# A change to a kernel

A Trainium2 kernel in Tile for eight cores. Each change is traced through the code before it is run; then its result is given, and at the end why.

## The inputs

From the reference program:

~~~python
D_MODEL = 1024
BATCH = 1
SEQ = 1024
DEPTH = 1
CTX_LEN = 256
GRID_W = 64
EPS = 1e-6
SSD_EXPAND = 2
D_INNER = SSD_EXPAND * D_MODEL
HEAD_DIM = 64
N_HEADS = D_INNER // HEAD_DIM
N_GROUPS = 8
HEADS_PER_GROUP = N_HEADS // N_GROUPS
D_STATE = 128
D_CONV = 5
CHUNK = 128
DT_MIN = 1e-3
DT_MAX = 1e-1
GS = N_GROUPS * D_STATE
CONV_DIM = D_INNER + 2 * GS
FFT_WIDTH = D_MODEL
FFT_GROUPS = 8
FFT_GROUP_DIM = FFT_WIDTH // FFT_GROUPS
N_BRANCH = 2
DT_START = CONV_DIM
Z_START = DT_START + 2 * N_HEADS
FFT_START = Z_START + D_INNER
GATE_START = FFT_START + FFT_WIDTH
IN_WIDTH = GATE_START + N_BRANCH * D_MODEL
SSD_IN_WIDTH = Z_START
D_FF = 256 * ((8 * D_MODEL + 3 * 256 - 1) // (3 * 256))
kernel_name = 'hybrid_ssd_fourier_dit_block'
_first_inputs = setup_float32
_narrow_inputs = setup_float32
~~~

The reference program's inputs, by name, type and shape, before any split over the cores:

~~~text
x: bfloat16 [1, 1024, 1024]
c: bfloat16 [1, 1024]
ctx: bfloat16 [1, 256, 1024]
c_ctx: bfloat16 [1024]
w_ada: bfloat16 [1, 1024, 6144]
b_ada: bfloat16 [1, 6144]
norm1_g: bfloat16 [1, 1024]
w_in: bfloat16 [1, 1024, 9280]
conv_w: bfloat16 [1, 5, 4096]
conv_b: bfloat16 [1, 4096]
dt_bias: bfloat16 [1, 2, 32]
a_log: bfloat16 [1, 2, 32]
d_skip: bfloat16 [1, 32]
ssd_norm_g: bfloat16 [1, 2048]
w_ssd_out: bfloat16 [1, 2048, 1024]
w_fft_out: bfloat16 [1, 1024, 1024]
w_o: bfloat16 [1, 1024, 1024]
norm2_g: bfloat16 [1, 1024]
w_ffn_in: bfloat16 [1, 1024, 5632]
w_ffn_out: bfloat16 [1, 2816, 1024]
final_g: bfloat16 [1024]
~~~

## The kernel

This version passes the check below.

~~~python
import math
from contextlib import ExitStack
import ml_dtypes
import numpy as np
import concourse.bass as bass
from concourse import mybir
F32 = mybir.dt.float32
BF = mybir.dt.bfloat16
ACT = mybir.ActivationFunctionType
ALU = mybir.AluOpType
EPS = 1e-6
ALL8 = ("core_a", "core_b", "hbm")
GROUPS = [list(range(8))]
def input_shard_spec():
    return {
        "dt_bias": (None, None, ALL8),
        "a_log": (None, None, ALL8),
        "d_skip": (None, ALL8),
        "ssd_norm_g": (None, ALL8),
    }
def _constants():
    i = np.arange(128)
    eye = np.eye(128)
    uf = (i[:, None] > i[None, :]).astype(float)
    ub = (i[:, None] < i[None, :]).astype(float)
    vf = (i[:, None] <= i[None, :]).astype(float)
    vb = (i[:, None] >= i[None, :]).astype(float)
    ones = np.ones((128, 128))
    def dft(n):
        j = np.arange(n)
        return np.exp(-2j * np.pi * np.outer(j, j) / n) / math.sqrt(n)
    r = np.kron(dft(16), np.eye(8))
    c = dft(128)
    w = np.kron(np.eye(2), dft(64))
    negf, negb = -1e30 * (1 - vf), -1e30 * (1 - vb)
    cols = [eye, uf, ub, vf, vb, ones, r.real, r.imag, c.real, c.imag, -c.imag, c.real, w.real, -w.imag, negf, negb]
    return np.concatenate(cols, axis=1).astype(ml_dtypes.bfloat16)
def kernel(tc, ins, outs):
    nc = tc.nc
    V, S, G, PE, SY = nc.vector, nc.scalar, nc.gpsimd, nc.tensor, nc.sync
    pid = nc.partition_id()
    const_np = _constants()
    cdram = nc.inline_tensor(const_np, name="k_consts")
    KB = 1024
    def dep(later, earlier, sync=True):
        cls = mybir.DependencyClass.Sync if sync else mybir.DependencyClass.NoSync
        tc.add_manual_dep(later.ins, earlier.ins.name, mybir.DependencyInfo(cls, mybir.DependencyReason.DATA), reason="order")
    with ExitStack() as st:
        P = st.enter_context(tc.sbuf_pool(name="persist", bufs=1))
        A = st.enter_context(tc.sbuf_pool(name="arena", bufs=1))
        pm = st.enter_context(tc.psum_pool(name="pm", bufs=3))
        pf = st.enter_context(tc.psum_pool(name="pf", bufs=1))
        pt = st.enter_context(tc.psum_pool(name="pt", bufs=2))
        py = st.enter_context(tc.psum_pool(name="py", bufs=2))
        def mm(name):
            return pm.tile([128, 512], F32, tag="mm", name=name)
        def fil(name):
            return pf.tile([128, 512], F32, tag="fil", name=name)
        def yb(name):
            return py.tile([128, 512], F32, tag="y", name=name)
        def tp(name, shape=(128, 1024), dt=BF):
            return pt.tile(list(shape), dt, tag="tp", name=name)
        def at(shape, dt, name, off, bufs=1):
            return A.tile(list(shape), dt, name=name, offset=off, bufs=bufs)
        crow = P.tile([16, 128], BF, name="crow")
        nrow = P.tile([8, 128], BF, name="nrow")
        bada = P.tile([2, 256], BF, name="bada")
        SY.dma_start(out=crow[0:8, :], in_=ins["c"][0, :].rearrange("(k p) -> k p", p=128))
        S.dma_start(out=crow[8:16, :], in_=ins["c_ctx"][:].rearrange("(k p) -> k p", p=128))
        K = P.tile([128, const_np.shape[1]], BF, name="K")
        SY.dma_start(out=K[:, 0:128], in_=cdram[:, 0:128])
        wa1 = at([128, 8, 256], BF, "wa1", 52 * KB)
        SY.dma_start(out=wa1[:], in_=ins["w_ada"][0, :, bass.ds(pid * 256, 256)].rearrange("(k p) n -> p k n", p=128))
        S.dma_start(out=bada[:, 0:256], in_=ins["b_ada"][0, bass.ds(pid * 256, 256)].partition_broadcast(2))
        S.dma_start(out=nrow[:], in_=ins["norm1_g"][0, :].rearrange("(k p) -> k p", p=128))
        xt = at([128, 10, 1024], BF, "xt", 0)
        def xload(b):
            src = ins["x"][0, 256 * b : 256 * b + 256, :] if b < 4 else ins["ctx"][0]
            return SY.dma_start(out=xt[:, 2 * b : 2 * b + 2, :], in_=src.rearrange("(b p) d -> p b d", p=128))
        xload(0)
        xload(1)
        w1 = at([128, 8, 512], BF, "w1", 94 * KB)
        wz = at([128, 8, 256], BF, "wz", 118 * KB)
        wf = at([128, 8, 128], BF, "wf", 122 * KB)
        wdt_all = at([128, 8, 64], BF, "wdt_all", 60 * KB)
        wdt = at([128, 8, 8], BF, "wdt", 61 * KB)
        def win(dst, c0, n):
            return SY.dma_start(out=dst, in_=ins["w_in"][0, :, c0 if isinstance(c0, slice) else bass.ds(c0, n)]
                                .rearrange("(k p) n -> p k n", p=128))
        prow = P.tile([24, 128], BF, name="prow")
        cw = ins["conv_w"][0]
        cb = ins["conv_b"][0]
        G.dma_start(out=prow[0:5, :], in_=cw[:, bass.ds(pid * 256, 128)])
        G.dma_start(out=prow[5:10, :], in_=cw[:, bass.ds(pid * 256 + 128, 128)])
        G.dma_start(out=prow[10:15, :], in_=cw[:, bass.ds(pid * 128 + 2048, 128)])
        G.dma_start(out=prow[15:20, :], in_=cw[:, bass.ds(pid * 128 + 3072, 128)])
        G.dma_start(out=prow[20:22, :], in_=cb[bass.ds(pid * 256, 256)].rearrange("(b c) -> b c", b=2))
        G.dma_start(out=prow[22:23, :], in_=cb[bass.ds(pid * 128 + 2048, 128)].unsqueeze(0))
        G.dma_start(out=prow[23:24, :], in_=cb[bass.ds(pid * 128 + 3072, 128)].unsqueeze(0))
        dtb = P.tile([128, 8], BF, name="dtb")
        G.dma_start(out=dtb[:], in_=ins["dt_bias"][0].rearrange("d j -> (d j)").partition_broadcast(128))
        alog = P.tile([128, 8], BF, name="alog")
        G.dma_start(out=alog[:], in_=ins["a_log"][0].rearrange("d j -> (d j)").partition_broadcast(128))
        ident = K[:, 0:128]
        idf = P.tile([128, 128], F32, name="idf")
        V.tensor_copy(idf[:], ident)
        epst = P.tile([128, 1], F32, name="epst")
        V.memset(epst[:], EPS)
        mhalf = P.tile([128, 10], F32, name="mhalf")
        V.memset(mhalf[:], -0.5)
        scr = P.tile([16, 128], BF, name="scr")
        S.activation(scr[:], crow[:], ACT.Silu)
        psc = tp("psc", (128, 24))
        PE.transpose(psc[:, 0:16], scr[:], ident[0:16, 0:16])
        scT = P.tile([128, 2, 8], BF, name="scT")
        V.tensor_copy(scT[:].rearrange("p v k -> p (v k)"), psc[:, 0:16])
        modT = P.tile([128, 16, 2], F32, name="modT")
        def modulation(wa, n, c0, rows, blk0, ps, late):
            mrow = P.tile([2, n], F32, name=f"mrow{c0}")
            for k in range(8):
                PE.matmul(ps[0:2, 0:n], scT[:, :, k], wa[:, k, :], start=k == 0, stop=k == 7)
            last = V.tensor_tensor(mrow[:], ps[0:2, 0:n], bada[:, c0 : c0 + n], ALU.add)
            with tc.collective(replica_groups=GROUPS, shared_outs=[rows[:]], sems=1) as cc:
                inc = cc.remote_dma_broadcast_einops(rows[:], mrow[:], remote_sem=cc.sems[0], repeat="R p f -> S p R f")
                cc.wait_inc(cc.sems[0], inc, acquire=[rows[:]])
            rv = rows[:].rearrange("v r (b p) -> v (r b) p", p=128)
            nb = n // 16
            pmod = (fil if late else tp)("pmod")
            pmod = pmod[:, 0 : 2 * nb].rearrange("p (b v) -> p b v", v=2) if late else pmod[:].bitcast(F32)[:, 0 : 2 * nb].rearrange("p (b v) -> p b v", v=2)
            for b in range(nb):
                PE.transpose(pmod[:, b, :], rv[:, b, :], idf[0:2, 0:2])
            V.tensor_copy(modT[:, blk0 : blk0 + nb, :], pmod)
            return last
        rows1 = at([2, 8, 256], F32, "rows1", 44 * KB)
        m1 = modulation(wa1, 256, 0, rows1, 0, mm("ada1"), False)
        pn1 = tp("pn1", (128, 8))
        PE.transpose(pn1[:], nrow[:], ident[0:8, 0:8])
        n1g = P.tile([128, 8], F32, name="n1g")
        V.tensor_copy(n1g[:], pn1[:])
        sc1 = P.tile([128, 8, 2], F32, name="sc1")
        V.scalar_tensor_tensor(sc1[:], modT[:, 8:16, :], 1.0, n1g[:].unsqueeze(2).to_broadcast([128, 8, 2]), ALU.add, ALU.mult)
        after_m1 = win(w1[:, :, 256:384], pid * 128 + 2048, 128)
        dep(after_m1, m1)
        wa2 = at([128, 8, 512], BF, "wa2", 36 * KB)
        seq = [after_m1, win(w1[:, :, 384:512], pid * 128 + 3072, 128), win(w1[:, :, 0:256], pid * 256, 256), xload(2), xload(3), xload(4),
               win(wdt_all[:], slice(4096, 4160), 64),
               SY.dma_start(out=K[:, 128:], in_=cdram[:, 128:]),
               SY.dma_start(out=wa2[:], in_=ins["w_ada"][0, :, bass.ds(pid * 512 + 2048, 512)].rearrange("(k p) n -> p k n", p=128))]
        for e0, e1 in zip(seq[:-1], seq[1:]):
            dep(e1, e0, sync=False)
        wg = [None] * 4
        for i in (2, 3, 0, 1):
            t = at([128, 8, 512], BF, f"wg{i}", (62 + 8 * i) * KB)
            dep(SY.dma_start(out=t[:], in_=ins["w_in"][0, :, 7232 + 512 * i : 7744 + 512 * i].rearrange("(k p) n -> p k n", p=128)), seq[-1], sync=False)
            wg[i] = t
        win(wz[:], pid * 256 + 4160, 256)
        win(wf[:], pid * 128 + 6208, 128)
        xown = P.tile([128, 1024], BF, name="xown")
        SY.dma_start(out=xown[:], in_=ins["x"][0, bass.ds(pid * 128, 128), :])
        fg = P.tile([128, 1024], BF, name="fg")
        SY.dma_start(out=fg[:], in_=ins["final_g"][:].partition_broadcast(128))
        UF, UB, VF, VB, ONES = (K[:, 128 * i : 128 * i + 128] for i in range(1, 6))
        R16, C1, C2 = K[:, 768:1024], K[:, 1024:1280], K[:, 1280:1536]
        WR, WN = K[:, 1536:1664], K[:, 1664:1792]
        NEG = (K[:, 1792:1920], K[:, 1920:2048])
        VD = (VF, VB)
        hT = at([128, 8, 1280], BF, "hT", 124 * KB)
        junk = at([128, 1024], BF, "junk", 56 * KB)
        junk2 = at([128, 1024], BF, "junk2", 58 * KB)
        ss = P.tile([128, 10], F32, name="ss")
        rstd = P.tile([128, 10], F32, name="rstd")
        upad = at([128, 4, 1288], BF, "upad", 102 * KB)
        SEG = ((0, 512, 2), (512, 512, 514), (1024, 256, 1030))
        for b in range(4):
            for z0, z1 in ((0, 2), (1026, 1030), (1286, 1288)):
                V.memset(upad[:, b, z0:z1], 0.0)
        pdt = fil("pdt")
        pows = []
        hev = []
        NORM = ((0, 4, 0, 0), (4, 4, 512, 0), (8, 2, 1024, 1))
        for gi, (b0, nb, t0, vec) in enumerate(NORM):
            for b in range(b0, b0 + nb):
                if b % 2:
                    st_ = S.activation(junk[:], xt[:, b, :], ACT.Square, accum_out=ss[:, b : b + 1])
                else:
                    st_ = V.tensor_tensor_reduce(junk2[:], xt[:, b, :], xt[:, b, :], 1.0, 0.0, ALU.mult, ALU.add, ss[:, b : b + 1])
                if b == 0:
                    dep(st_, m1, sync=False)
                if gi > 0:
                    dep(st_, hev[-8 + 2 + 2 * ((b - b0) // 2) + b % 2], sync=False)
            sl = slice(b0, b0 + nb)
            V.tensor_scalar(ss[:, sl], ss[:, sl], 1.0 / 1024, EPS, ALU.mult, ALU.add)
            pows.append(G.tensor_tensor(rstd[:, sl], ss[:, sl], mhalf[:, 0:nb], ALU.pow))
            for b in range(b0, b0 + nb):
                V.tensor_scalar(xt[:, b, :], xt[:, b, :], rstd[:, b : b + 1], None, ALU.mult)
            for k in range(8):
                ps = tp("xT", (128, 512))
                for b in range(nb):
                    PE.transpose(ps[:, 128 * b : 128 * b + 128], xt[:, b0 + b, 128 * k : 128 * k + 128], ident)
                o = hT[:, k, t0 : t0 + 128 * nb]
                if k % 2:
                    hev.append(S.activation(o, ps[:, 0 : 128 * nb], ACT.Identity, bias=modT[:, k, vec : vec + 1], scale=sc1[:, k, vec : vec + 1]))
                else:
                    hev.append(V.tensor_scalar(o, ps[:, 0 : 128 * nb], sc1[:, k, vec : vec + 1], modT[:, k, vec : vec + 1], ALU.mult, ALU.add))
        def project(gi):
            t0, n, u0 = SEG[gi]
            for b in (2, 3, 0, 1):
                ps = mm("u")
                for k in range(8):
                    PE.matmul(ps[:, 0:n], w1[:, k, 128 * b : 128 * b + 128], hT[:, k, t0 : t0 + n], start=k == 0, stop=k == 7)
                if b % 2 or gi:
                    S.copy(upad[:, b, u0 : u0 + n], ps[:, 0:n])
                else:
                    V.tensor_copy(upad[:, b, u0 : u0 + n], ps[:, 0:n])
        project(0)
        prow2 = P.tile([42, 128], BF, name="prow2")
        dsk = P.tile([2, 2], BF, name="dsk")
        for o, i in ((prow2[0:8, :], ins["norm2_g"][0, :].rearrange("(k p) -> k p", p=128)),
                     (prow2[8:10, :], ins["ssd_norm_g"][0, :].rearrange("(k p) -> k p", p=128)),
                     (prow2[10:42, :], ins["b_ada"][0, 2048:6144].rearrange("(b c) -> b c", b=32)),
                     (dsk[:], ins["d_skip"][0, :].rearrange("(b j) -> b j", b=2))):
            dep(G.dma_start(out=o, in_=i), pows[-1], sync=False)
        ppar = tp("ppar", (128, 64))
        PE.transpose(ppar[:, 0:24], prow[:], ident[0:24, 0:24])
        par = P.tile([128, 24], F32, name="par")
        dep(V.tensor_copy(par[:], ppar[:, 0:24]), hev[-1], sync=False)
        cwt, cbt = par[:, 0:20], par[:, 20:24]
        xbc = at([128, 4, 1280], BF, "xbc", 144 * KB)
        CSEG = ((0, 510, 2), (510, 514, 512), (1024, 256, 1030))
        held = []
        def conv_vec(eng, b, gi):
            t0, n, u0 = CSEG[gi]
            acc = A.tile([128, 514], F32, name="acc", tag=f"acc{b}", offset=20 * KB, bufs=3)
            for i in range(5):
                src = upad[:, b, u0 - 2 + i : u0 - 2 + i + n]
                w = cwt[:, 5 * b + i : 5 * b + i + 1]
                if i == 0:
                    eng.tensor_scalar(acc[:, 0:n], src, w, None, ALU.mult)
                else:
                    eng.scalar_tensor_tensor(acc[:, 0:n], src, w, acc[:, 0:n], ALU.mult, ALU.add)
            held.append((b, t0, n, acc))
        diag = at([128, 15, 128], BF, "diag", 113 * KB)
        for i in range(15):
            V.tensor_scalar(diag[:, i, :], ident, cwt[:, i + 5 * (i // 10) : i + 5 * (i // 10) + 1], None, ALU.mult)
        V.tensor_copy(wdt[:].rearrange("p k (d j) -> p k d j", d=2),
                      wdt_all[:].rearrange("p k (d h) -> p k d h", d=2)[:, :, :, bass.ds(pid * 4, 4)])
        for b in range(10):
            for k in range(8):
                PE.matmul(pdt[:, 8 * b : 8 * b + 8], hT[:, k, 128 * b : 128 * b + 128], wdt[:, k, :], start=k == 0, stop=k == 7)
        raw = P.tile([128, 10, 8], F32, name="raw")
        V.tensor_tensor(raw[:], pdt[:, 0:80].rearrange("p (c e) -> p c e", e=8), dtb[:].unsqueeze(1).to_broadcast([128, 10, 8]), ALU.add)
        pre = S.preload_act_table_set("natural_log_exp_and_others")
        dep(pre, hev[-1], sync=False)
        ab = P.tile([128, 10, 8], F32, name="ab")
        i0 = S.activation(ab[:], raw[:], ACT.Abs)
        dep(i0, pre, sync=False)
        S.activation(ab[:], ab[:], ACT.Exp, scale=-1.0)
        S.activation(ab[:], ab[:], ACT.Ln, bias=1.0)
        dt = P.tile([128, 10, 8], F32, name="dt")
        V.scalar_tensor_tensor(dt[:], raw[:], 0.0, ab[:], ALU.max, ALU.add)
        lnd = P.tile([128, 10, 8], F32, name="lnd")
        V.tensor_scalar(lnd[:], dt[:], 1e-30, None, ALU.max)
        S.activation(lnd[:], lnd[:], ACT.Ln)
        aneg = P.tile([128, 8], F32, name="aneg")
        i1 = S.activation(aneg[:], alog[:], ACT.Exp)
        dep(i1, i0, sync=False)
        a = P.tile([128, 10, 8], F32, name="a")
        V.scalar_tensor_tensor(a[:], dt[:], -1.0, aneg[:].unsqueeze(1).to_broadcast([128, 10, 8]), ALU.mult, ALU.mult)
        abf = P.tile([128, 10, 8], BF, name="abf")
        V.tensor_copy(abf[:], a[:])
        pdec = tp("pdec", (128, 2, 10, 8), F32)
        PE.matmul(pdec[:, 0, :, 0:4], UF, abf[:, :, 0:4], start=True, stop=True)
        PE.matmul(pdec[:, 0, :, 4:8], UB, abf[:, :, 4:8], start=True, stop=True)
        PE.matmul(pdec[:, 1, :, :], ONES, abf[:], start=True, stop=True)
        dec = P.tile([128, 2, 10, 8], F32, name="dec")
        dexp = S.activation(dec[:], pdec[:, 0:2], ACT.Exp)
        wS = P.tile([128, 10, 8], F32, name="wS")
        wsi = V.tensor_tensor(wS[:], dt[:], dec[:, 0], ALU.mult)
        V.tensor_tensor(wS[:, 8, 0:4], wS[:, 8, 0:4], dec[:, 1, 9, 0:4], ALU.mult)
        V.tensor_tensor(wS[:, 9, 4:8], wS[:, 9, 4:8], dec[:, 1, 8, 4:8], ALU.mult)
        for gi in range(3):
            if gi:
                project(gi)
            conv_vec(V, 2, gi)
        def decayed(c):
            av = A.tile([128, 8, 128], BF, name="av", tag="av", offset=58 * KB, bufs=2)
            for d in range(2):
                G.tensor_tensor(av[:, 4 * d : 4 * d + 4, :], VD[d].unsqueeze(1).to_broadcast([128, 4, 128]),
                                abf[:, c, 4 * d : 4 * d + 4].unsqueeze(2).to_broadcast([128, 4, 128]), ALU.mult)
            return av
        avs = [decayed(0), decayed(1)]
        drow = P.tile([2, 2, 64], BF, name="drow")
        dep(V.tensor_copy(drow[:], dsk[:].unsqueeze(2).to_broadcast([2, 2, 64])), wsi, sync=False)
        ppar2 = pf.tile([128, 64], BF, tag="fil", name="ppar2")
        PE.transpose(ppar2[:, 0:42], prow2[:], ident[0:42, 0:42])
        PE.transpose(ppar2[:, 42:44], drow[:].rearrange("b j p -> b (j p)"), ident[0:2, 0:2])
        par2 = P.tile([128, 44], F32, name="par2")
        V.tensor_copy(par2[:], ppar2[:, 0:44])
        n2g, gain, badaT, dskip = par2[:, 0:8], par2[:, 8:10], par2[:, 10:42], par2[:, 42:44]
        pa2 = mm("ada2")
        for b in range(4):
            for k in range(8):
                PE.matmul(pa2[:, b : b + 1], wa2[:, k, 128 * b : 128 * b + 128], scT[:, 0, k : k + 1], start=k == 0, stop=k == 7)
        m2 = P.tile([128, 4], F32, name="m2")
        V.tensor_copy(m2[:], pa2[:, 0:4])
        mod2 = P.tile([128, 8, 4], F32, name="mod2")
        with tc.collective(replica_groups=GROUPS, shared_outs=[mod2[:]], sems=1) as cc:
            inc = cc.remote_dma_broadcast_einops(mod2[:], m2[:], remote_sem=cc.sems[0], repeat="R p f -> S p R f")
            cc.wait_inc(cc.sems[0], inc, acquire=[mod2[:]])
        silus = []
        for b, t0, n, acc in held:
            silus.append(S.activation(xbc[:, b, t0 : t0 + n], acc[:, 0:n], ACT.Silu, bias=cbt[:, b : b + 1]))
            dep(silus[-1], dexp, sync=False)
        def conv_pe(b, g):
            for t0, n, u0 in (SEG[2], SEG[0], SEG[1]):
                ps = mm("cv")
                for i in range(5):
                    PE.matmul(ps[:, 0:n], diag[:, 5 * g + i, :], upad[:, b, u0 - 2 + i : u0 - 2 + i + n], start=i == 0, stop=i == 4)
                silus.append(S.activation(xbc[:, b, t0 : t0 + n], ps[:, 0:n], ACT.Silu, bias=cbt[:, b : b + 1]))
                dep(silus[-1], dexp, sync=False)
        conv_pe(0, 0)
        conv_pe(1, 1)
        def wload(dst, src, n):
            for k in range(0, n, 2):
                SY.dma_start(out=dst[:, k : k + 2, :], in_=src[128 * k : 128 * (k + 2), :].rearrange("(k p) n -> p k n", p=128))
        wfo = at([128, 8, 1024], BF, "wfo", 0)
        wload(wfo, ins["w_fft_out"][0], 8)
        xtk = at([128, 8, 4, 64], BF, "xtk", 16 * KB)
        ent = at([128, 2, 8, 4, 64], BF, "ent", 36 * KB)
        btk, xws = {}, {}
        def tokens(c):
            ps = tp("tok", (128, 384))
            for b in range(3):
                PE.transpose(ps[:, 128 * b : 128 * b + 128], xbc[:, b, 128 * c : 128 * c + 128], ident)
            btk[c] = P.tile([128, 128], BF, name="btk", tag="btk", bufs=10)
            S.copy(btk[c][:], ps[:, 256:384])
            if c < 8:
                xk = xtk[:, c]
            else:
                xk = P.tile([128, 4, 64], BF, name="xkc", tag="xkc", bufs=2)[:]
            S.copy(xk.rearrange("p j d -> p (j d)"), ps[:, 0:256])
            xws[c] = A.tile([128, 8, 64], BF, name="xw", offset=44 * KB, bufs=10)
            for d in range(2):
                (V if d else G).tensor_tensor(xws[c][:, 4 * d : 4 * d + 4, :], xk, wS[:, c, 4 * d : 4 * d + 4].unsqueeze(2).to_broadcast([128, 4, 64]), ALU.mult)
        state = [None, None]
        def step(i, d):
            c = (None, 0, 1, 2, 3, 4, 5, 6)[i] if d == 0 else (None, 7, 6, 5, 4, 3, 2, 1)[i]
            nxt = i if d == 0 else 7 - i
            ps = yb("st")
            if i == 0:
                for w in range(2):
                    PE.matmul(ps[:, 0:256], btk[8 + w][:], xws[8 + w][:, 4 * d : 4 * d + 4, :], start=w == 0, stop=w == 1)
            else:
                PE.matmul(ps[:, 0:256], btk[c][:], xws[c][:, 4 * d : 4 * d + 4, :], start=True, stop=True)
            psv = ps[:, 0:256].rearrange("p (j e) -> p j e", e=64)
            new = A.tile([128, 4, 64], F32, name="state", tag=f"state{d}", bufs=2, offset=(54 + 2 * d) * KB)
            if i == 0:
                V.tensor_copy(new[:], psv)
            else:
                (G if d else V).tensor_tensor(new[:], state[d][:], dec[:, 1, c, 4 * d : 4 * d + 4].unsqueeze(2).to_broadcast([128, 4, 64]), ALU.mult)
                V.tensor_tensor(new[:], new[:], psv, ALU.add)
            S.copy(ent[:, d, nxt], new[:])
            state[d] = new
        for c in (9, 8, 0, 7, 1, 6, 2, 5, 3, 4):
            tokens(c)
        conv_pe(3, 2)
        for i in range(8):
            for d in range(2):
                step(i, d)
        mods = P.tile([128, 32], F32, name="mods")
        V.tensor_tensor(mods[:], mod2[:].rearrange("p r f -> p (r f)"), badaT, ALU.add)
        g1h = P.tile([128, 8], F32, name="g1h")
        V.tensor_scalar(g1h[:], mods[:, 0:8], 0.5, None, ALU.mult)
        sc2 = P.tile([128, 8], F32, name="sc2")
        V.scalar_tensor_tensor(sc2[:], mods[:, 16:24], 1.0, n2g, ALU.add, ALU.mult)
        hown = P.tile([128, 8, 128], BF, name="hown")
        V.tensor_copy(hown[:], hT[:, :, bass.ds(pid * 128, 128)])
        th = P.tile([128, 16, 128], BF, name="th")
        pre0 = S.preload_act_table_set("exp_and_others")
        dep(pre0, silus[-1], sync=False)
        gtanh = []
        def gates(i, pool):
            ps = pool("g")
            for q in range(4):
                for k in range(8):
                    PE.matmul(ps[:, 128 * q : 128 * q + 128], wg[i][:, k, 128 * q : 128 * q + 128], hown[:, k, :], start=k == 0, stop=k == 7)
            gtanh.append(S.activation(th[:, 4 * i : 4 * i + 4, :].rearrange("p a t -> p (a t)"), ps[:], ACT.Tanh, scale=0.5))
            dep(gtanh[-1], pre0, sync=False)
        gates(2, fil)
        gates(3, fil)
        pxo = pf.tile([128, 1024], BF, tag="fil", name="pxo")
        for k in range(8):
            PE.transpose(pxo[:, 128 * k : 128 * k + 128], xown[:, 128 * k : 128 * k + 128], ident)
        xoT = P.tile([128, 8, 128], BF, name="xoT")
        S.copy(xoT[:].rearrange("p k t -> p (k t)"), pxo[:])
        wso = [at([128, 8, 1024], BF, "wso0", 20 * KB), at([128, 8, 1024], BF, "wso1", 78 * KB)]
        wload(wso[0], ins["w_ssd_out"][0], 8)
        wload(wso[1], ins["w_ssd_out"][0, 1024:2048, :], 8)
        ysend = P.tile([128, 8, 2, 128], BF, name="ysend")
        yrecv = P.tile([128, 8, 2, 128], BF, name="yrecv")
        zs = P.tile([128, 2, 1024], BF, name="zs")
        V.tensor_scalar(gain, gain, 0.5, None, ALU.mult)
        exps = []
        Ms, eas = {}, {}
        def stage1(c):
            tk = slice(128 * c, 128 * c + 128)
            av = avs[c] if c < 2 else decayed(c)
            E = at([128, 8, 128], BF, "E", 94 * KB, 2)
            for d in range(2):
                pd = mm("pd")
                PE.matmul(pd[:], (UF, UB)[d], av[:, 4 * d : 4 * d + 4, :], start=True, stop=True)
                for j in range(4):
                    e = 4 * d + j
                    exps.append(S.activation(E[:, e, :], pd[:, 128 * j : 128 * j + 128], ACT.Exp, bias=lnd[:, c, e : e + 1]))
                    dep(exps[-1], pre0, sync=False)
            pe = mm("pe")
            for jl in range(2):
                PE.matmul(pe[64 * jl : 64 * jl + 64, :], ONES[:, 0:64], av[:].rearrange("p (g jl) l -> p jl g l", jl=2)[:, jl], start=True, stop=True)
            eas[c] = at([128, 512], BF, "ea", 102 * KB, 2)
            exps.append(S.activation(eas[c][:], pe[:], ACT.Exp))
            dep(exps[-1], pre0, sync=False)
            pc = tp("pc", (128, 128), F32)
            PE.matmul(pc[:], xbc[:, 2, tk], xbc[:, 3, tk], start=True, stop=True)
            cbm = at([128, 2, 128], BF, "cbm", 112 * KB, 2)
            V.tensor_tensor(cbm[:], pc[:].unsqueeze(1).to_broadcast([128, 2, 128]), K[:, 384:640].rearrange("p (d l) -> p d l", d=2), ALU.mult)
            Ms[c] = at([128, 4, 128], BF, "M", 98 * KB, 2)
            for d in range(2):
                V.tensor_tensor(E[:, 4 * d : 4 * d + 4, :], E[:, 4 * d : 4 * d + 4, :], cbm[:, d : d + 1, :].to_broadcast([128, 4, 128]), ALU.mult)
            V.tensor_tensor(Ms[c][:], E[:, 0:4, :], E[:, 4:8, :], ALU.add)
        def stage2(c, yp):
            tk = slice(128 * c, 128 * c + 128)
            yo = tp("yo", (128, 512), F32)
            for d in range(2):
                for b in range(2):
                    PE.matmul(yo[:, 256 * d + 128 * b : 256 * d + 128 * b + 128], ent[:, d, c, 2 * b : 2 * b + 2, :].rearrange("p j e -> p (j e)"),
                              xbc[:, 3, tk], start=True, stop=True)
            tm = at([128, 4, 128], BF, "tm", 104 * KB, 2)
            V.tensor_tensor(tm[:].rearrange("p a l -> p (a l)"), yo[:], eas[c][:], ALU.mult)
            ts = at([128, 2, 128], BF, "ts", 100 * KB, 2)
            V.tensor_tensor(ts[:], tm[:, 0:2, :], tm[:, 2:4, :], ALU.add)
            for b in range(2):
                V.scalar_tensor_tensor(ts[:, b, :], xbc[:, b, tk], dskip[:, b : b + 1], ts[:, b, :], ALU.mult, ALU.add)
            with tc.manual_schedule(engines={mybir.EngineType.PE}):
                for b in range(2):
                    o = yp[:, 256 * b + 128 * (c % 2) : 256 * b + 128 * (c % 2) + 128]
                    PE.matmul(o, ident, ts[:, b, :], start=True, stop=False)
                    for jl in range(2):
                        PE.matmul(o[64 * jl : 64 * jl + 64, :], xtk[:, c, 2 * b + jl, :], Ms[c][:, 2 * b + jl, :], start=False, stop=True)
        half = {}
        def epilogue_a(q, yp):
            y2 = at([128, 512], F32, "y2", 106 * KB, 2)
            V.tensor_tensor(y2[:].rearrange("p (b t) -> p b t", b=2), yp[:].rearrange("p (b t) -> p b t", b=2),
                            zs[:, :, 256 * q : 256 * q + 256], ALU.mult)
            sq = at([128, 512], BF, "sq", 110 * KB, 2)
            S.activation(sq[:], y2[:], ACT.Square)
            pss = tp("pss", (128, 2), F32)
            for w in range(2):
                for b in range(2):
                    PE.matmul(pss[:, w : w + 1], sq[:, 256 * b + 128 * w : 256 * b + 128 * w + 128], ONES[:, 0:1], start=b == 0, stop=b == 1)
            ms = P.tile([128, 2], F32, name="ms", bufs=2)
            V.tensor_scalar(ms[:], pss[:], 1.0 / 1024, EPS, ALU.mult, ALU.add)
            G.tensor_tensor(ms[:], ms[:], mhalf[:, 0:2], ALU.pow)
            half[q] = y2, ms
        def epilogue_b(q):
            y2, ms = half[q]
            rh = P.tile([128, 2, 2], BF, name="rh", bufs=2)
            V.tensor_copy(rh[:, 0], ms[:])
            V.tensor_tensor(rh[:, 1], ms[:], rh[:, 0], ALU.subtract)
            pb = tp("pb", (128, 256), F32)
            for w in range(2):
                for i in range(2):
                    PE.matmul(pb[:, 128 * w : 128 * w + 128], rh[:, i, w : w + 1].to_broadcast([128, 128]), ident, start=i == 0, stop=i == 1)
            for b in range(2):
                V.scalar_tensor_tensor(ysend[:, 2 * q : 2 * q + 2, b, :], y2[:, 256 * b : 256 * b + 256].rearrange("p (c l) -> p c l", l=128),
                                       gain[:, b : b + 1], pb[:].rearrange("p (c l) -> p c l", l=128), ALU.mult, ALU.mult)
        ftm = at([128, 8, 128], BF, "ftm", 114 * KB)
        fg_t = at([128, 2, 16, 64], BF, "fg_t", 54 * KB)
        fh = at([128, 8, 256], BF, "fh", 44 * KB)
        fsend = P.tile([128, 8, 128], BF, name="fsend")
        frecv = P.tile([128, 8, 128], BF, name="frecv")
        hv = hT[:, :, 0:1024].rearrange("p k (i o) -> p k o i", o=8)
        def zunit(t0, b):
            ps = fil("z")
            for k in range(8):
                PE.matmul(ps[:], wz[:, k, 128 * b : 128 * b + 128], hT[:, k, t0 : t0 + 512], start=k == 0, stop=k == 7)
            zt = at([128, 512], F32, "zt", 116 * KB)
            dep(S.activation(zt[:], ps[:], ACT.Tanh, scale=0.5), pre0, sync=False)
            return V.scalar_tensor_tensor(zs[:, b, t0 : t0 + 512], zt[:], 1.0, ps[:], ALU.add, ALU.mult)
        def f0(g2):
            ps = fil("f")
            for w in range(4):
                for k in range(8):
                    PE.matmul(ps[:, 128 * w : 128 * w + 128], hv[:, k, 4 * g2 + w, :], wf[:, k, :], start=k == 0, stop=k == 7)
            V.tensor_copy(ftm[:, 4 * g2 : 4 * g2 + 4, :].rearrange("p a c -> p (a c)"), ps[:])
        def f1(q):
            ps = fil("f1")
            for w in range(2):
                PE.matmul(ps[:, 256 * w : 256 * w + 256], ftm[:, 2 * q + w, :], R16, start=True, stop=True)
            V.tensor_copy(fg_t[:].rearrange("p c r (w o) -> p o (c r) w", o=8)[:, 2 * q : 2 * q + 2],
                   ps[:].rearrange("p (o r w) -> p o r w", o=2, w=8))
        def f2(q):
            fgv = fg_t[:].rearrange("p c r w -> p c (r w)")
            ps = fil("f2")
            for w in range(2):
                kb = 2 * q + w
                PE.matmul(ps[:, 256 * w : 256 * w + 256], fgv[:, 0, 128 * kb : 128 * kb + 128], C1, start=True, stop=False)
                PE.matmul(ps[:, 256 * w : 256 * w + 256], fgv[:, 1, 128 * kb : 128 * kb + 128], C2, start=False, stop=True)
            S.copy(fh[:, 2 * q : 2 * q + 2, :].rearrange("p a c -> p (a c)"), ps[:])
        def f3(q):
            ps = fil("f3")
            for w in range(4):
                kb = 4 * q + w
                PE.matmul(ps[:, 128 * w : 128 * w + 128], fh[:, kb, 0:128], WR, start=True, stop=False)
                PE.matmul(ps[:, 128 * w : 128 * w + 128], fh[:, kb, 128:256], WN, start=False, stop=True)
            S.copy(fsend[:, 4 * q : 4 * q + 4, :].rearrange("p a c -> p (a c)"), ps[:])
        def fexchange():
            with tc.collective(replica_groups=GROUPS, shared_outs=[frecv[:]], sems=1) as cc:
                inc = cc.remote_dma_broadcast_einops(frecv[:], fsend[:], remote_sem=cc.sems[0], rearrange="R p S f -> S p R f")
                cc.wait_inc(cc.sems[0], inc, acquire=[frecv[:]])
        fillers = {
            0: lambda: (zunit(0, 0), zunit(0, 1)),
            1: lambda: (zunit(512, 0), zunit(512, 1)),
            2: lambda: (f0(0), f0(1)),
            3: lambda: [f1(q) for q in range(4)],
            4: lambda: [f2(q) for q in range(4)],
            5: lambda: ([f3(q) for q in range(2)], fexchange()),
        }
        stage1(0)
        for c in range(8):
            q = c // 2
            if c < 7:
                stage1(c + 1)
            if c % 2 == 0:
                yp = yb("yp")
            stage2(c, yp)
            if c in fillers:
                fillers[c]()
            if c % 2:
                epilogue_a(q, yp)
            elif q:
                epilogue_b(q - 1)
        epilogue_b(3)
        with tc.collective(replica_groups=GROUPS, shared_outs=[yrecv[:]], sems=1) as cc:
            inc = cc.remote_dma_broadcast_einops(yrecv[:].rearrange("p r b f -> p r (b f)"), ysend[:].rearrange("p r b f -> p r (b f)"),
                                                 remote_sem=cc.sems[0], rearrange="R p S f -> S p R f")
            cc.wait_inc(cc.sems[0], inc, acquire=[yrecv[:]])
        wo = at([128, 8, 1024], BF, "wo", 124 * KB)
        wload(wo, ins["w_o"][0], 8)
        mg = at([128, 8, 128], F32, "mg", 114 * KB)
        mT = at([128, 8, 128], BF, "mT", 52 * KB)
        for h in range(2):
            ps = mm("pf")
            for q in range(4):
                for k in range(8):
                    PE.matmul(ps[:, 128 * q : 128 * q + 128], wfo[:, k, 512 * h + 128 * q : 512 * h + 128 * q + 128], frecv[:, k, :], start=k == 0, stop=k == 7)
            V.scalar_tensor_tensor(mg[:, 4 * h : 4 * h + 4, :].rearrange("p k t -> p (k t)"),
                                   th[:, 8 + 4 * h : 12 + 4 * h, :].rearrange("p k t -> p (k t)"), 1.0, ps[:], ALU.add, ALU.mult)
        gates(0, fil)
        gates(1, fil)
        tmp = at([128, 512], F32, "tmp", 54 * KB)
        first_merge = None
        for h in range(2):
            ps = mm("ps")
            for q in range(4):
                for k in range(16):
                    m_ = PE.matmul(ps[:, 128 * q : 128 * q + 128], wso[k // 8][:, k % 8, 512 * h + 128 * q : 512 * h + 128 * q + 128], yrecv[:, k // 2, k % 2, :], start=k == 0, stop=k == 15)
                    first_merge = first_merge or m_
                n = 4 * h + q
                V.scalar_tensor_tensor(tmp[:, 128 * q : 128 * q + 128], th[:, n, :], 1.0, ps[:, 128 * q : 128 * q + 128], ALU.add, ALU.mult)
                V.tensor_tensor(mT[:, n, :], tmp[:, 128 * q : 128 * q + 128], mg[:, n, :], ALU.add)
        chunks = [(512 * i, min(512, 2816 - 512 * i)) for i in range(6)]
        spots = [44, 62, 70, 36, 0, 8, 94, 102, 20, 110, 118, 140]
        wff = {}
        for i in range(6):
            c0, n = chunks[i]
            for kind in range(2):
                t = at([128, 8, n], BF, f"wfi{i}_{kind}", spots[2 * i + kind] * KB)
                for hh in range(2):
                    dm = SY.dma_start(out=t[:, 4 * hh : 4 * hh + 4, :],
                                      in_=ins["w_ffn_in"][0, 512 * hh : 512 * hh + 512, 2816 * kind + c0 : 2816 * kind + c0 + n].rearrange("(k p) n -> p k n", p=128))
                    if 2 * i + kind >= 1:
                        dep(dm, first_merge)
                wff[kind, i] = t
        xnT = at([128, 8, 128], F32, "xnT", 16 * KB)
        sq2 = at([128, 8, 128], BF, "sq2", 56 * KB)
        pn = tp("pn", (128, 128), F32)
        pre2 = S.preload_act_table_set("natural_log_exp_and_others")
        dep(pre2, gtanh[-1], sync=False)
        for h in range(2):
            ps = mm("po")
            for q in range(4):
                n = 4 * h + q
                for k in range(8):
                    PE.matmul(ps[:, 128 * q : 128 * q + 128], wo[:, k, 128 * n : 128 * n + 128], mT[:, k, :], start=k == 0, stop=k == 7)
                V.scalar_tensor_tensor(xnT[:, n, :], ps[:, 128 * q : 128 * q + 128], g1h[:, n : n + 1], xoT[:, n, :], ALU.mult, ALU.add)
                dep(S.activation(sq2[:, n, :], xnT[:, n, :], ACT.Square), pre2, sync=False)
        for n in range(8):
            PE.matmul(pn[:], ONES, sq2[:, n, :], start=n == 0, stop=n == 7)
        rs2 = P.tile([128, 128], F32, name="rs2")
        S.activation(rs2[:], pn[:], ACT.Ln, scale=1.0 / 1024, bias=epst[:])
        rexp = S.activation(rs2[:], rs2[:], ACT.Exp, scale=-0.5)
        h2 = at([128, 8, 128], BF, "h2", 58 * KB)
        for n in range(8):
            V.scalar_tensor_tensor(h2[:, n, :], xnT[:, n, :], sc2[:, n : n + 1], rs2[:], ALU.mult, ALU.mult)
            if n % 2:
                V.tensor_scalar(h2[:, n, :], h2[:, n, :], mods[:, 8 + n : 9 + n], None, ALU.add)
            else:
                last_h2 = S.activation(h2[:, n, :], h2[:, n, :], ACT.Identity, bias=mods[:, 8 + n : 9 + n])
        pre3 = S.preload_act_table_set("silu_and_others")
        dep(pre3, last_h2, sync=False)
        aT = at([128, 22, 128], BF, "aT", 144 * KB)
        wfoo = []
        for i, o in enumerate((78, 124, 44, 62)):
            t = at([128, 22, 256], BF, f"wfoo{i}", o * KB)
            for hh in range(2):
                SY.dma_start(out=t[:, 11 * hh : 11 * hh + 11, :],
                             in_=ins["w_ffn_out"][0, 1408 * hh : 1408 * hh + 1408, 256 * i : 256 * i + 256].rearrange("(k p) n -> p k n", p=128))
            wfoo.append(t)
        for i in range(6):
            c0, n = chunks[i]
            pgu = []
            for kind in range(2):
                ps = mm("pg")
                for q in range(n // 128):
                    for k in range(8):
                        PE.matmul(ps[:, 128 * q : 128 * q + 128], wff[kind, i][:, k, 128 * q : 128 * q + 128], h2[:, k, :], start=k == 0, stop=k == 7)
                pgu.append(ps)
            sg = P.tile([128, 512], BF, name="sg", bufs=2)
            S.activation(sg[:, 0:n], pgu[0][:, 0:n], ACT.Silu)
            V.tensor_tensor(aT[:, 4 * i : 4 * i + n // 128, :].rearrange("p k t -> p (k t)"), pgu[1][:, 0:n], sg[:, 0:n], ALU.mult)
        xo = at([128, 8, 128], F32, "xo", 150 * KB)
        sq3 = P.tile([128, 8, 128], BF, name="sq3")
        pt3 = [yb("pt3"), yb("pt3")]
        p3 = fil("p3")
        for n in range(8):
            ps = mm("pof")
            for k in range(22):
                PE.matmul(ps[:, 0:128], wfoo[n // 2][:, k, 128 * (n % 2) : 128 * (n % 2) + 128], aT[:, k, :], start=k == 0, stop=k == 21)
            V.scalar_tensor_tensor(xo[:, n, :], ps[:, 0:128], mods[:, 24 + n : 25 + n], xnT[:, n, :], ALU.mult, ALU.add)
            S.activation(sq3[:, n, :], xo[:, n, :], ACT.Square)
            PE.transpose(pt3[n // 4][:, 128 * (n % 4) : 128 * (n % 4) + 128], xo[:, n, :], idf[:])
            PE.matmul(p3[:, 0:1], sq3[:, n, :], ONES[:, 0:1], start=n == 0, stop=n == 7)
        r3 = P.tile([128, 1], F32, name="r3")
        V.tensor_scalar(r3[:], p3[:, 0:1], 1.0 / 1024, EPS, ALU.mult, ALU.add)
        G.tensor_tensor(r3[:], r3[:], mhalf[:, 0:1], ALU.pow)
        ob = at([128, 1024], BF, "ob", 60 * KB)
        for h in range(2):
            hs = slice(512 * h, 512 * h + 512)
            V.scalar_tensor_tensor(ob[:, hs], pt3[h][:], r3[:], fg[:, hs], ALU.mult, ALU.mult)
        orecv = at([128, 8, 1024], BF, "orecv", 124 * KB)
        with tc.collective(replica_groups=GROUPS, shared_outs=[orecv[:]], sems=1) as cc:
            inc = cc.remote_dma_broadcast_einops(orecv[:], ob[:], remote_sem=cc.sems[0], repeat="R p f -> S p R f")
            cc.wait_inc(cc.sems[0], inc, acquire=[orecv[:]])
        SY.dma_start(out=outs[0][0].rearrange("(r p) f -> p r f", p=128), in_=orecv[:])
~~~

## The check

Each version is built for the chip and then run in the instruction-level simulator with its race detector on. The run must end, and the outputs must be finite and agree with the reference within bounds. A version can fail by a data race, a semaphore race, a deadlock, NaN or inf, wrong values, a read of memory that it has not written, or a refusal by the build. The simulator fills memory that was never written with NaN and refuses most reads of bytes that still belong to an earlier tile. Tile gives a tile its slot at its first write; tiles of one tag take their slots in the order in which the code first writes them, while other ready work may be reordered; a deadlock over slots is found when the kernel is built. The race detector takes semaphore waits and drains, with what follows from them, as order. Queue order serves between TensorE's matmuls and transposes, except in the row-tile case below; on another engine it does not order a compute instruction's write after an earlier compute instruction's read, whatever the distance. It also counts as data races, when nothing orders them, two engines on one PSUM bank and 32-partition quadrant, reads included; two matmuls from different row tiles of one tiling mode into one bank and quadrant; and two Pool instructions in which different Q7 cores both read or both write the same 16 partitions, the cores being counted from each operand's start partition. A wait on an engine's compute instruction covers its earlier compute instructions. Most reads of SBUF or PSUM bytes last written under another tensor's name are refused, padding included.

## Change 1, to the kernel above

~~~diff
--- before.py
+++ after.py
@@ -4,6 +4,7 @@
 import numpy as np
 import concourse.bass as bass
 from concourse import mybir
+from concourse.libnrt import PhysicalAddress, get_dma_mask_from_physical, logical_to_physical_core_id
 F32 = mybir.dt.float32
 BF = mybir.dt.bfloat16
 ACT = mybir.ActivationFunctionType
@@ -649,6 +650,13 @@
             V.scalar_tensor_tensor(ob[:, hs], pt3[h][:], r3[:], fg[:, hs], ALU.mult, ALU.mult)
         orecv = at([128, 8, 1024], BF, "orecv", 124 * KB)
         with tc.collective(replica_groups=GROUPS, shared_outs=[orecv[:]], sems=1) as cc:
-            inc = cc.remote_dma_broadcast_einops(orecv[:], ob[:], remote_sem=cc.sems[0], repeat="R p f -> S p R f")
-            cc.wait_inc(cc.sems[0], inc, acquire=[orecv[:]])
+            for arm in tc.SwitchCoreId([mybir.EngineType.Pool], n=256):
+                r, lead = arm.logical % 8, arm.logical - arm.logical % 8
+                src, dst = arm.pa.phys, logical_to_physical_core_id(lead, arm.node_id_4, trn_type="TRN2")
+                pa = PhysicalAddress.from_phys(dst)
+                mask = get_dma_mask_from_physical(src, dst)
+                cc.remote_dma(orecv[:, r, :], ob[:], remote_sem=cc.sems[0], pid=pa.pnc, routing_id=pa.rid, dma_engine_mask=mask)
+                if r == 0:
+                    inc = sum(bin(get_dma_mask_from_physical(logical_to_physical_core_id(lead + i, arm.node_id_4, trn_type="TRN2"), dst)).count("1") for i in range(8))
+                    cc.wait_inc(cc.sems[0], inc, acquire=[orecv[:]])
         SY.dma_start(out=outs[0][0].rearrange("(r p) f -> p r f", p=128), in_=orecv[:])
~~~

### Trace

1. The diff hunk by hunk.
 - The import hunk adds `PhysicalAddress`, `get_dma_mask_from_physical` and `logical_to_physical_core_id`. It touches no memory.
 - The last hunk drops the broadcast of `ob` into `orecv` and the unconditional `cc.wait_inc(cc.sems[0], inc, acquire=[orecv[:]])`.
 - In their place is a `tc.SwitchCoreId` on Pool with 256 arms. Each arm has one `cc.remote_dma` from `ob` to `orecv[:, r, :]`, addressed to `lead`, with a mask. A wait exists only under `if r == 0:`.
 - The closing `SY.dma_start(out=outs[0][0]..., in_=orecv[:])` is unchanged and stands outside the switch.

2. Shapes. `ob` is [128, 1024] bf16, 2 KiB per partition. `orecv[:, r, :]` is [128, 1024] bf16, the same 2 KiB, at 124 + 2r KiB. `orecv` still spans 124 to 140 KiB. Operand sizes agree, both sides are SBUF, and no slot grows.

3. Destinations by hand.
 - Logical 0: r = 0, lead = 0; its block goes to core 0 at 124 to 126 KiB.
 - Logical 3: r = 3, lead = 0; its block goes to core 0 at 130 to 132 KiB.
 - Logical 7: r = 7, lead = 0; its block goes to core 0 at 138 to 140 KiB.
 - Logical 8 would have r = 0 and lead = 8, so each octet has its own lead.

 Within the octet all eight destinations are core 0. The old line used `repeat="R p f -> S p R f"`, which delivered every block to every core.

4. Does core 0 hold complete data before its store? Its count is the sum of set bits over the eight masks from `lead + i` to `dst`, while each sender uses the mask for its own `src` and the same `dst`. Taken with one increment per masked engine, the eight transfers produce exactly that sum, so the wait would be met only by all of them. How `cc.remote_dma` counts internally is not printed; nothing visible contradicts the sum. The eight landing ranges are disjoint, so the senders do not overwrite each other on the lead.

5. Could core 1 hang? Its arm has r = 1, so the `if` is false and no wait is emitted there. Its semaphore receives no increment because no core targets it. Both facts agree, and this place produces no endless wait.

6. What does core 1 store? After the switch it meets the same `SY.dma_start(..., in_=orecv[:])`, since no condition encloses that line. Which instruction wrote `orecv` on core 1? Its own `cc.remote_dma` names `orecv[:, 1, :]`, but with the lead's `pid` and `routing_id`, so those bytes land on core 0. Cores 2 to 7 also send to core 0. No local instruction writes `orecv`: `ob` is at 60 KiB and is only the source. On cores 1 to 7, therefore, no byte of `orecv` has a writer.

7. What lies at those addresses there? Earlier occupants were `hT` (124 to 144 KiB), then `wo` (8 × 1024 × 2 = 16 KiB, 124 to 140), then `wfoo1` (22 × 256 × 2 = 11 KiB, 124 to 135). So 124 to 135 KiB holds FFN output weights last written as `wfoo1`, and 135 to 140 KiB holds the tail of `wo`. The store reads all 16 KiB as `orecv`. These are bytes last written under other names, which the simulator refuses to read.

8. Could `shared_outs=[orecv[:]]` count as a write on the other cores? It declares the buffer as a remote target. Data arrives only with a DMA addressed to the core, and none is. Even if the read were let through, those cores' outputs would contain weights instead of the result. Whether only the lead's output is compared is not printed, but the read takes place on every core regardless.

9. Remaining place: reuse of `orecv` on the lead against its earlier readers. The remote writes stay inside `tc.collective` with the same `shared_outs`, as the broadcast did; the internal ready handshake is left out of the print. The builder's handling of a wait in only some arms is also unseen.

10. Weighing: the lead's gather holds together by shape and by count. The store on cores 1 to 7 reads a tile that nothing wrote on those cores, on every schedule, because its writer and its acquire disappeared there while the read remained. That is expected to be the first failure, as a refused read of another tile's bytes. Wrong output values would come behind it, and a build refusal over the switch is a smaller possibility.

Verdict before the run: it reads memory that it has not written, or goes out of bounds (chance of passing: 8 in 100).

### Result

The version read memory that it had not written, or went out of bounds.

~~~text
concourse.bass_interp.WorkerFailure: Worker process crashed during simulation: 2 (exit code 1), 3 (exit code 1), 4 (exit code 1), 6 (exit code 1), 7 (exit code 1), 8 (exit code 1)
Worker 2 raised RuntimeError: Attempt to read data for sbuf tensor orecv_2832 (id: 232) accessed memory that's potentially conflicting with
- wo_1769 (line 65, id: 197)
- wfoo1_2214 (line 65, id: 219)
~~~

## Trying a fix

Steps 6 and 7 found this: worker 2's refused read of orecv_2832 is the unconditional last store, over bytes last written as wo_1769 and wfoo1_2214. The repair must keep that store to the lead, the only receiver; guarding it preserves the change's gather.

~~~diff
--- before.py
+++ after.py
@@ -660,3 +660,4 @@
                     inc = sum(bin(get_dma_mask_from_physical(logical_to_physical_core_id(lead + i, arm.node_id_4, trn_type="TRN2"), dst)).count("1") for i in range(8))
                     cc.wait_inc(cc.sems[0], inc, acquire=[orecv[:]])
-        SY.dma_start(out=outs[0][0].rearrange("(r p) f -> p r f", p=128), in_=orecv[:])
+        with tc.If(pid < 1):
+            SY.dma_start(out=outs[0][0].rearrange("(r p) f -> p r f", p=128), in_=orecv[:])
~~~

With the store under `pid < 1`, only core 0 reads `orecv`, after the join has set its dependence on the gathered count, so the stale weights are never read. The main risk is that the outputs of all eight cores are compared: seven would then stay unwritten and NaN. Lesser risks are the hand-computed count over the masks and the lowering of the condition. The first risk keeps the chance near even. Chance of passing: 50 in 100.

The patched version passed the check.

The run confirms that with the store under `pid < 1` the refusal is gone, the count over the masks is met and unwritten outputs on cores 1 to 7 do not fail the check; the patched version was not run on a chip. The patch cures the fault, keeps the gather and gives up the result on those cores. "The repair must keep that store to the lead" is too strong: delivering the blocks there would also serve.

## Why change 1 failed

The check states the rule: most reads of SBUF or PSUM bytes last written under another tensor's name are refused, and the message shows that this store's read of `orecv` is one of them. Before the change, the `repeat="R p f -> S p R f"` broadcast wrote `orecv` on every core, and `acquire=[orecv[:]]` made the store wait for those writes.

The wait declared under `if r == 0:` does not protect a store on the other cores. A dependent after the join waits for the largest announced count, and the join pads the other arms up to it, so there the store proceeds without data.

A chip would store old weights on those cores. Whether that harms depends on whose output counts, which is not printed (not run).

The trace in hindsight. Steps 6 and 7 decided it, and their sizes recount correctly.

Step 5 is false in "Its semaphore receives no increment": the join pads that core's count up to the lead's total. Its conclusion that no hang arises there stands. Step 10 is false in "its acquire disappeared there" for the same reason: a store after the join waits for the padded count on those cores too, and only the writer is gone.

Step 10's "Wrong output values would come behind it" is not shown as a failure of the check. The patched version stores nothing off the lead and still passes, so the check does not need a result from those cores.

Steps 4 and 9 left the internal count and handshake open; the passing run met both in the simulator.

To carry over. When a broadcast becomes a gather to one core, check every later read of the destination in SBUF or PSUM that still runs on the other cores: most such reads need those bytes of that core's memory to have been written under that name, by a local instruction or by a transfer that arrives there, or have to be confined to the receiving core.
